# A change to a kernel

A Trainium2 kernel in raw Bass. Each change is traced through the code before it is run; then its result is given, and at the end why.

## The inputs

From the reference program:

~~~python
D_MODEL = 1024
BATCH = 1
SEQ = 256
DEPTH = 2
EXPAND = 2
WIDTH = EXPAND * D_MODEL
HEAD_DIM = 128
A_HEADS = WIDTH // HEAD_DIM
B_HEADS = WIDTH // HEAD_DIM
N_A = DEPTH // 2
N_B = DEPTH - N_A
CHUNK = 64
Q_BLOCK = 128
EPS = 1e-6
HEAD_DIM_2 = 64
A_HEADS_2 = 8
A_KV_HEADS = 2
A_WIDTH = A_HEADS_2 * HEAD_DIM_2
A_KV_WIDTH = A_KV_HEADS * HEAD_DIM_2
IDX_HEADS = 4
IDX_DIM = 64
IDX_SCALE = (IDX_HEADS * IDX_DIM) ** -0.5
TOPK_MAX = 256
POOL_WINDOWS = (2, 4, 8, 16)
POOL_GROUP = 128
POOL_WIDTH = POOL_GROUP * len(POOL_WINDOWS)
EVEN_MIX_WIDTH = A_WIDTH + POOL_WIDTH
EVEN_IN_COLS = A_WIDTH + 2 * A_KV_WIDTH + IDX_HEADS * IDX_DIM + IDX_DIM + IDX_HEADS + POOL_WIDTH
C_HEADS = 16
C_WIDTH = C_HEADS * HEAD_DIM_2
D_FF = -(-8 * D_MODEL // (3 * 256)) * 256
N_EVEN = (DEPTH + 1) // 2
N_ODD = DEPTH // 2
_drawn_inputs = setup_inputs
def setup_inputs(seed=0):
    out = dict(first_inputs(seed))
    for name, value in second_inputs(seed + 1).items():
        if name != "x":
            out[name + "_2"] = value
    return out
def setup_inputs(seed=0):
    import zlib
    import numpy as np
    out = dict(_drawn_inputs(seed))
    spreads = {}
    factors = {'norm_g': 4.352,
     'a_onorm_g': 6.526,
     'kv_mod_b': 7.15,
     'kv_norm_g': 8.0,
     'kv_fb': 3.01,
     'k_norm_g': 8.0,
     'b_q_norm_g': 8.0,
     'ev_q_norm_g_2': 5.831,
     'ev_k_norm_g_2': 8.0,
     'norm_ffn_g_2': 5.614,
     'ev_pool_scale_2': 5.528}
    for name, (base, spread) in spreads.items():
        noise = np.random.default_rng([zlib.crc32(name.encode()), seed]).standard_normal(out[name].shape)
        drawn = base * np.exp(spread * noise) if base else spread * noise
        out[name] = __import__('jax').numpy.asarray(drawn.astype(out[name].dtype))
    for name, factor in factors.items():
        out[name] = (out[name] * factor).astype(out[name].dtype)
    return out
~~~

## The kernel

This version passes the check below. Parts that the changes do not touch are left out, as marked.

~~~python
from contextlib import ExitStack
import numpy as np
import concourse.bass as bass
from concourse import mybir
from concourse.alu_op_type import AluOpType as ALU
ACT = mybir.ActivationFunctionType
F32 = mybir.dt.float32
F32R = mybir.dt.float32r
I32 = mybir.dt.int32
X = mybir.AxisListType.X
P = 128
D = 1024
T = 256
NT = T // P
KD = D // P
W = 2048
HA = W // P
CHUNK = 64
NC = T // CHUNK
HALF = 512
# ... lines 21 to 30 left out
LOW = -3e38
NRAW = 3
PIECE = 2048
NSPLIT = 4
PART = PIECE // 2
ARRAY = 4096
S3 = P + T
Q0, Q1 = slice(0, P), slice(P, S3)
# ... lines 39 to 41 left out
def weight_pieces():
    pieces = [("mod", m, q) for m in range(4) for q in range(2)]
    mods = [(m, q) for m in range(4, 14) for q in range(2)]
    for n in range(32):
        pieces.append(("a_in", n))
# ... lines 47 to 58 stand in the diff
    pieces += [("ev_out", n) for n in range(4)]
    def ffn(layer):
        order = []
# ... lines 62 to 71 left out
def units():
    out = []
    def add(stage, engines):
        out.extend((stage, e) for e in engines)
# ... lines 76 to 78 left out
    add("a_q", "v" * 8)
    add("a_g", "a" * 8)
    add("norm1", "aaaa")
# ... lines 82 to 89 stand in the diff
    add("ev_v", "a")
    add("ev_q", "vv")
    add("ev_u", "aa")
# ... lines 93 to 102 left out
def build(nc, a, const, mask, out):
    PIECES = weight_pieces()
    AT = {t: n for n, t in enumerate(PIECES)}
    UNITS = units()
    FIRST = {}
    for n, (s, _) in enumerate(UNITS):
        FIRST.setdefault(s, n)
    with ExitStack() as ctx:
# ... lines 111 to 115 left out
        w_hi = sb("w_hi", [P, NSPLIT * PART], F32R)
        w_lo = sb("w_lo", [P, NSPLIT * PART], F32R)
        with nc.sbuf_tensor("act_f32", [P, 2, 16 * T], F32) as act_f32:
            pass
        act_hi = sb("act_hi", [P, 16, T], F32R)
        act_lo = sb("act_lo", [P, 16, T], F32R)
        f_parts = sb("f_parts", [48, T], F32R)
        f_pick = sb("f_pick", [48, HA], F32R)
        big = sb("big", [P, 5, ARRAY])
# ... lines 125 to 131 left out
        work = sb("work", [P, 3584])
        ident, ones, ones64 = cst[:, 0:128], cst[:, 128:256], cst[:, 256:384]
        neg_after, neg_ones = cst[:, 384:512], cst[:, 512:640]
        causal = cst[:, 640:1024]
# ... lines 136 to 140 left out
        SELF, KV = 0, KD
# ... lines 142 to 156 left out
        q_gain = small[:, 108:109]
        ev_q_gain = small[:, 109:110]
        eps_t = small[:, 110:111]
        row_max, row_neg = small[:, 112:116], small[:, 116:120]
        row_sum, row_inv = small[:, 120:124], small[:, 124:128]
# ... lines 162 to 164 left out
        cnt, rest = small[:, 208:209], small[:, 209:210]
        mod_tmp = small[:, 210:214]
        forget_b = small[0:HA, 214:215]
# ... lines 168 to 175 stand in the diff
        mod_summed = sem("mod_piece_summed")
        h_hi, h_lo, h_used = sem("h_hi_written"), sem("h_lo_written"), sem("keys_h_read")
        self_hi, self_lo = sem("self_h_hi_written"), sem("self_h_lo_written")
# ... lines 179 to 183 left out
        unit_ready = sem("unit_ready")
        unit_free = {"a": sem("unit_read_by_act"), "v": sem("unit_read_by_dve")}
        mod_cols, mod_read = sem("mod_cols_ready"), sem("mod_cols_read")
# ... lines 187 to 189 left out
        def before(engine, u):
            return sum(1 for _, e in UNITS[:u + 1] if e == engine)
# ... lines 192 to 202 left out
        for n, piece in enumerate(PIECES):
# ... lines 204 to 210 left out
            elif kind == "forget":
                src = by_k(slot(n)[:, 0:KD * HA]).rearrange("p k (a n) -> p k a n", a=1)
                add_half(n, src.to_broadcast([P, KD, 8, HA]), lambda v: v.rearrange("p (k a n) -> p k a n", k=KD, a=8))
            elif kind == "ev_small":
                w = by_k(slot(n)[:, 0:KD * 68])
                src = w[:, :, 0:HD2].rearrange("p k (a n) -> p k a n", a=1)
                add_half(n, src.to_broadcast([P, KD, 2, HD2]), lambda v: v.rearrange("p (k a n) -> p k a n", k=KD, a=2))
                add_half(n, w[:, :, 64:68], lambda v: by_k(v[:, 0:KD * 4]))
            elif kind == "ev_kv":
                w = by_k(slot(n))
                for g in range(2):
                    src = w[:, :, g * HD2:(g + 1) * HD2].rearrange("p k (a n) -> p k a n", a=1)
# ... lines 223 to 239 left out
        def half_flat(tensor, s):
            place = HALVES[s][1]
            return tensor[:, place * PART:(place + 1) * PART]
        def previous_in(s):
            return next((r for r in range(s - 1, -1, -1) if HALVES[r][1] == HALVES[s][1]), None)
        def wait_read(eng, stage, i):
            u = FIRST[stage] + i
            eng.wait_ge(unit_free[UNITS[u][1]], before(UNITS[u][1], u))
        half_use = {}
        unit_half = {}
# ... lines 250 to 262 left out
        def st(name):
            if name not in S:
                S[name] = sem(name)
            return S[name]
# ... lines 267 to 325 left out
        o_full = work[:, 3072:3584].rearrange("p (b t) -> p b t", b=2)
        h_full = work[:, 2560:3584].rearrange("p (b n) -> p b n", b=2)
        h_self = big[:, 4, NT * D:].rearrange("p (k t) -> p k t", k=KD)
        kN, v2_rows, qN, silu_g2 = grid(0), big[:, 1, :].rearrange("p (t n) -> p t n", t=NT), grid(2), grid(3)
        h_sq = work[:, 0:1024].rearrange("p (b n) -> p b n", b=2)
# ... lines 331 to 339 stand in the diff
        evki = big[:, 0, 2048:2304]
        evv = big[:, 0, 2304:2560].rearrange("p (t d) -> p t d", t=2)
        PAD = 16
        u_pad = big[:, 1, 0:4 * (PAD + T)].rearrange("p (g t) -> p g t", g=4)
        run_a = big[:, 1, 1088:1088 + PAD + T]
# ... lines 345 to 349 left out
        cut = big[:, 3, 1152:1152 + T]
# ... lines 351 to 369 left out
        def vector_rows(eng, vecs, rows, sem_):
            r = 0
            for name, n in vecs:
                src = a[name]
                if len(src.shape) == 2:
                    src = src.rearrange("a b -> (a b)")
                eng.dma_start(rows[r:r + n, :], src.rearrange("(r c) -> r c", c=P)).then_inc(sem_, 16)
                r += n
        @block.gpsimd
        def _(pool):
# ... lines 380 to 392 left out
            def split_output(i, full, done, freed, chunk):
                pool.wait_ge(done, i + 1)
                pool.tensor_copy(act_hi[:, chunk, :], full).then_inc(st("out_hi"), 1)
                outs[0] += 1
                pool.wait_ge(st("out_hi"), outs[0])
                pool.tensor_tensor(act_lo[:, chunk, :], full, act_hi[:, chunk, :].bitcast(F32), ALU.subtract)\
                    .then_inc(freed, 1)
# ... lines 400 to 404 left out
            for u in range(4):
                pair = slice(2 * u, 2 * u + 2)
                wait_read(pool, "norm1", u)
                pool.tensor_copy(act_hi[:, pair, :], h_self[:, pair, :]).then_inc(self_hi, 1)
                pool.wait_ge(self_hi, u + 1)
# ... lines 410 to 416 stand in the diff
            pool.wait_ge(st("fx_out"), HA)
            pool.memset(u_pad[:, :, 0:PAD], 0.0)
            pool.memset(run_a[:, 0:PAD], 0.0)
            link(pool.memset(run_b[:, 0:PAD], 0.0))
            for g in range(4):
                wait_read(pool, "ev_u", g // 2)
                u = u_pad[:, g, :]
                src, dst, spare = u, run_a, run_b
                step = 1
                for _ in range(g + 1):
                    link(pool.tensor_tensor(dst[:, PAD:], src[:, PAD:], src[:, PAD - step:PAD + T - step], ALU.add))
                    src, dst, spare = dst, spare, dst
# ... lines 429 to 450 left out
        def _(pe):
            unit = [0]
            def open_unit(stage):
                u = unit[0]
                assert UNITS[u][0] == stage, (u, UNITS[u], stage)
                if u >= 4:
                    pe.wait_ge(unit_free[UNITS[u - 4][1]], before(UNITS[u - 4][1], u - 4))
                unit[0] += 1
                return unit_bank(u)
            halves_used, y_count, half = [0], [0], [0]
            def used(s, ins=None):
                if ins is None:
                    half_use[s] = (unit_ready, unit[0])
                else:
                    halves_used[0] += 1
                    ins.then_inc(pe_used, 1)
                    half_use[s] = (pe_used, halves_used[0])
            def next_half(kind):
                s = half[0]
                assert PIECES[HALVES[s][0]][0] == kind, (PIECES[HALVES[s][0]], kind)
                half[0] += 1
                pe.wait_ge(hi_done, s + 1)
                return s
            def wait_lo(s):
                pe.wait_ge(lo_done, s + 1)
            def close_unit(ins, s):
                ins.then_inc(unit_ready, 1)
                unit_half[unit[0] - 1] = s
            def features(dst, s, base, fresh=None):
                wh, wl = by_k(half_flat(w_hi, s)), by_k(half_flat(w_lo, s))
                if fresh is not None:
                    if fresh < 2:
                        lo_sem, count = h_lo, 4 * fresh
                    else:
                        lo_sem, count = unit_free["v"], before("v", FIRST[f"norm{fresh}"]) - 1
# ... lines 486 to 492 left out
                    for k in range(KD):
                        if k % 2 == 0:
                            pe.wait_ge(lo_sem, count + k // 2 + 1)
# ... lines 496 to 504 left out
            def project_features(stage, kind, base, fresh=None):
                bank = open_unit(stage)
                s = next_half(kind)
                used(s, features(bank[:, 0:T], s, base, fresh))
                s = next_half(kind)
                close_unit(features(bank[:, T:2 * T], s, base), s)
                used(s)
            def project_tokens(stage, kind, base):
                banks = [open_unit(stage) for _ in range(NT)]
                for piece in range(2):
# ... lines 515 to 518 left out
                    wh = by_k(w_hi[:, place * PART:(place + 2) * PART])
                    wl = by_k(w_lo[:, place * PART:(place + 2) * PART])
                    out_cols = slice(piece * T, (piece + 1) * T)
                    for t in range(NT):
                        dst, tok = banks[t][:, out_cols], slice(t * P, (t + 1) * P)
# ... lines 524 to 530 left out
                        if piece == 1:
                            ins.then_inc(unit_ready, 1)
                            unit_half[unit[0] - 2 + t] = s2
                    if piece == 0:
                        used(s, ins)
                        half_use[s2] = half_use[s]
                    else:
                        used(s)
                        used(s2)
# ... lines 540 to 546 stand in the diff
                for group in ([[p] for p in parts] if last else [parts]):
                    for dst, tok, cols_ in group:
                        pe.matmul(dst, act_hi[:, chunk, tok], wh[:, cols_], start=first, stop=False)
                        pe.matmul(dst, act_lo[:, chunk, tok], wh[:, cols_], start=False, stop=False)
                    if not last:
                        wait_lo(s)
                    for dst, tok, cols_ in group:
                        ins = pe.matmul(dst, act_hi[:, chunk, tok], wl[:, cols_], start=False, stop=last)
                        if last:
                            ins.then_inc(y_ready, 1)
                if last:
                    y_count[0] += 4
                    half_use[s] = (y_ready, y_count[0])
# ... lines 560 to 565 stand in the diff
                        ready(k)
                    out_half(kind, base + k, k == 0, k == chunks - 1)
            def norm(j):
                first = unit[0]
                banks = [open_unit(f"norm{j}") for _ in range(4)]
                for t in range(NT):
                    for k in range(KD):
# ... lines 573 to 576 left out
                        if t == NT - 1 and k % 2 == 1:
                            ins.then_inc(unit_ready, 1)
                            unit_half[first + k // 2] = half[0] - 1
            def mod_columns(m):
                if m >= 2:
                    pe.wait_ge(mod_read, m - 1)
                bank = ps[:, 6 + m % 2, :]
                pe.wait_ge(mod_summed, 2 * (m + 1))
                if m in (4, 5, 14, 15):
                    ins = pe.matmul(bank, ones, acc[:, m % 2, :], start=True, stop=True)
                else:
                    for c in range(4):
                        ins = pe.matmul(bank[:, c:c + 1], acc[:, m % 2, c * P:(c + 1) * P], ones[:, 0:1],
                                        start=True, stop=True)
                ins.then_inc(mod_cols, 1)
            pe.wait_ge(c_in, 16)
            pe.wait_ge(ident_in, 16)
            pe.transpose(ps[:, 5, 0:KD], c_row, ident[0:KD, 0:KD]).then_inc(c_turned, 1)
# ... lines 595 to 597 left out
            mod_columns(0)
            mod_columns(1)
            mod_columns(2)
            mod_columns(3)
            norm(0)
# ... lines 603 to 609 stand in the diff
                    project_features(("a_f", "", "a_q", "a_g")[n // 8], "a_in", SELF, 0 if n == 0 else None)
                elif n % 2 == 1:
                    project_tokens("a_i", "a_in", SELF)
                for m in mod_end.get(("a_in", n), ()):
                    mod_columns(m)
                if n == 4:
                    pe.wait_ge(rows_b_in, 16 * (len(VEC_B) + 4))
                    pe.transpose(ps[:, 4, P:2 * P], vec_rows[1], ident).then_inc(rows_turned, 1)
# ... lines 618 to 663 left out
            pe.wait_ge(unit_free["a"], before("a", unit[0] - 1))
            pe.wait_ge(unit_free["v"], before("v", unit[0] - 1))
            pe.wait_ge(mod_read, 14)
# ... lines 667 to 677 left out
                    square_sums(i - 3)
            pe.wait_ge(st("o_used"), HA)
            out_project("a_out", HA, 0, lambda k: pe.wait_ge(st("ot_split"), k + 1))
# ... lines 681 to 695 stand in the diff
                    head_square_sums(ones, 7)
            bank = open_unit("forget")
            s = next_half("forget")
# ... lines 699 to 710 stand in the diff
                        if i >= 2:
                            pe.wait_ge(st(pre + "_max"), i - 1)
                        logits(i, ps[:, 4 + i % 2, :]).then_inc(st(pre + "_logits"), 1)
                    if 2 <= i < heads + 2:
                        h = i - 2
                        pe.wait_ge(st(pre + "_prob"), h + 1)
                        if h >= 2:
                            pe.wait_ge(st(pre + "_tcopied"), h - 1)
                        for b in range(3):
                            ins = pe.transpose(ps[:, 6 + h % 2, b * P:(b + 1) * P], prob[:, h % 3, b * P:(b + 1) * P], ident)
                        ins.then_inc(st(pre + "_turned"), 1)
                    if i >= 3:
# ... lines 723 to 754 stand in the diff
            bank = open_unit("ev_i")
            s = next_half("ev_small")
            used(s, features(bank[:, 0:T], s, SELF))
            s = next_half("ev_small")
            wh, wl = (by_k(half_flat(w, s)[:, 0:KD * 4]) for w in (w_hi, w_lo))
            wait_lo(s)
            for t in range(NT):
                dst, tok = bank[:, T + 4 * t:T + 4 * t + 4], slice(t * P, (t + 1) * P)
# ... lines 763 to 784 left out
            wh, wl = by_k(half_flat(w_hi, s)), by_k(half_flat(w_lo, s))
            wait_lo(s)
            for t in range(NT):
                dst, tok = bank[:, t * P:(t + 1) * P], slice(t * P, (t + 1) * P)
# ... lines 789 to 922 left out
        def _(act):
            def link(ins):
                then("act", act, ins)
            split = [0]
            def advance(upto):
                while split[0] <= min(upto, len(HALVES) - 1):
                    s = split[0]
                    n = HALVES[s][0]
                    wait_loaded(act, n)
                    for r in (s, s + 1) if isinstance(HALVES[s][3], tuple) and HALVES[s][3][1] == 0 else (s,):
                        if previous_in(r) is not None:
                            act.wait_ge(*half_use[previous_in(r)])
                    act.activation(half_view(w_hi, s), HALVES[s][2], ACT.Copy).then_inc(hi_done, 1)
                    split[0] += 1
# ... lines 937 to 1011 left out
            for u in range(8):
                bank = unit_of("a_g", u)
                if u == 0:
                    act.wait_ge(st("kin_ready"), 2 * HA)
                act.activation(silu_g[:, 2 * u:2 * u + 2, :], bank.rearrange("p (h t) -> p h t", h=2), ACT.Silu)\
                    .then_inc(unit_free["a"], 1)
            ln_exp_tables()
            advance(unit_half[FIRST["a_g"] + 7] + NSPLIT)
            def o_scale(h):
# ... lines 1021 to 1023 left out
                link(act.activation(o_r[:, h % 2, :], ps[:, 2 + h % 2, T:2 * T], ACT.Ln,
                                    scale=1.0 / P, bias=eps_t))
                act.activation(o_r[:, h % 2, :], o_r[:, h % 2, :], ACT.Exp, scale=-0.5).then_inc(st("orstd_ready"), 1)
            for i in range(HA + 4):
                if i < HA:
# ... lines 1029 to 1031 left out
                    act.activation(kst_sb[:, i % 2, :, :], ps[:, 6 + i % 2, 0:T].rearrange(
                        "p (t k) -> p t k", t=2), ACT.Copy).then_inc(st("kst_copied"), 1)
# ... lines 1034 to 1043 left out
            for u in range(4):
                act.wait_ge(h_used, u + 1)
                scaled(h_self[:, 2 * u, :], 1, 2 * u, scale1, shift1)
                scaled(h_self[:, 2 * u + 1, :], 1, 2 * u + 1, scale1, shift1).then_inc(unit_free["a"], 1)
            count = [0]
            normed_units = [("k", i) for i in range(8)] + [("q", i) for i in range(8)] + [
                ("ev_k", 0), ("ev_q", 0), ("ev_q", 1)]
            def square_unit(stage, i):
                n = count[0]
                bank = unit_of(stage, i)
                if n >= 2:
                    act.wait_ge(st("hssq_ready"), n - 1)
                act.activation(h_sq[:, n % 2, :], bank, ACT.Square).then_inc(st("hsq_ready"), 1)
                count[0] += 1
            def scale_unit(n, size):
# ... lines 1059 to 1065 stand in the diff
                if i >= 1:
                    scale_unit(i - 1, P)
            for u in range(8):
                bank = unit_of("v", u)
                act.activation(v2_rows[:, u % 2, (u // 2) * HALF:(u // 2 + 1) * HALF], bank, ACT.Copy)\
                    .then_inc(unit_free["a"], 1)
                if u == 1:
                    scale_unit(7, P)
            bank = unit_of("forget", 0)
            act.wait_ge(fb_in, 16)
            act.wait_ge(st("f_min"), 1)
# ... lines 1077 to 1087 stand in the diff
                    .then_inc(unit_free["a"], 1)
            def softmax_heads(pre, heads):
                for i in range(heads + 2):
                    if i < heads:
                        act.wait_ge(st(pre + "_max"), i + 1)
                        if i >= 3:
                            act.wait_ge(st(pre + "_turned"), i - 2)
                        for t, q in enumerate((Q0, Q1)):
                            c = 2 * (i % 2) + t
                            ins = act.activation(prob[:, i % 3, q], lg[:, i % 2, q], ACT.Exp,
                                                 bias=row_neg[:, c:c + 1], accum_out=row_sum[:, c:c + 1])
                            if t == 1:
                                ins.then_inc(st(pre + "_exp"), 1)
                    if i >= 2:
                        h = i - 2
                        act.wait_ge(st(pre + "_turned"), h + 1)
                        if h >= 2:
                            act.wait_ge(st(pre + "_o"), h - 1)
# ... lines 1106 to 1113 stand in the diff
            act.activation(evqi, bank.rearrange("p (c t) -> p c t", c=2), ACT.Copy).then_inc(unit_free["a"], 1)
            bank = unit_of("ev_i", 1)
            act.activation(evki, bank[:, 0:T], ACT.Copy)
            act.activation(w_idx, bank[:, T:T + 8], ACT.Copy, scale=float((HIDX * HD2) ** -0.5))\
                .then_inc(unit_free["a"], 1)
            for h in range(HIDX):
# ... lines 1120 to 1122 left out
                act.activation(relu_s[:, h % 2, :], ps[:, 4 + h, 0:S3], ACT.Relu).then_inc(st("ev_relu"), 1)
            square_unit("ev_k", 0)
            bank = unit_of("ev_v", 0)
            act.activation(evv, bank[:, 0:T].rearrange("p (t d) -> p t d", t=2), ACT.Copy).then_inc(unit_free["a"], 1)
# ... lines 1127 to 1130 left out
            for u in range(2):
                bank = unit_of("ev_u", u)
                act.activation(u_pad[:, 2 * u:2 * u + 2, PAD:], bank.rearrange("p (g t) -> p g t", g=2), ACT.Copy)\
                    .then_inc(unit_free["a"], 1)
# ... lines 1135 to 1149 left out
            for u in range(4):
                bank = unit_of("od_q", u)
                act.activation(odq[:, 2 * u:2 * u + 2, :], bank.rearrange("p (h t) -> p h t", h=2), ACT.Copy,
                               scale=float(HD2 ** -0.5)).then_inc(unit_free["a"], 1)
            for u in (0, 2):
                bank = unit_of("od_v", u)
                act.activation(odv[:, 0, (u // 2) * HALF:(u // 2 + 1) * HALF], bank, ACT.Copy)\
                    .then_inc(unit_free["a"], 1)
# ... lines 1158 to 1177 left out
        def _(dve):
            def link(ins):
                then("dve", dve, ins)
            split, piece_at = [0], [8]
            def advance(upto):
                while split[0] <= min(upto, len(HALVES) - 1):
                    s = split[0]
                    while piece_at[0] < HALVES[s][0]:
                        piece = PIECES[piece_at[0]]
                        piece_at[0] += 1
                        if piece[0] == "mod":
                            mod_sum(piece[1], piece[2])
                            if piece[2] == 1 and piece[1] not in (4, 14):
                                mod_take(piece[1] - 1)
                    dve.wait_ge(hi_done, s + 1)
                    dve.tensor_tensor(half_view(w_lo, s), HALVES[s][2], half_view(w_hi, s).bitcast(F32),
                                      ALU.subtract).then_inc(lo_done, 1)
                    split[0] += 1
            def unit_of(stage, i):
                u = FIRST[stage] + i
                advance(unit_half[u] + NSPLIT - 1)
                dve.wait_ge(unit_ready, u + 1)
                return unit_bank(u)
            def normalize(j):
                for t in range(NT):
                    dve.wait_ge(rstd_done, 2 * j + t + 1)
                    for n in range(2):
                        sl = slice(n * HALF, (n + 1) * HALF)
                        dve.tensor_scalar(xn[:, t, sl], x[:, t, sl], rstd[:, t:t + 1], None, ALU.mult).then_inc(xn_done, 1)
            def norm(j, base, scale, shift):
                if j > 0:
                    normalize(j)
                for u in range(4):
# ... lines 1211 to 1214 left out
                    if shift is None:
# ... lines 1216 to 1220 left out
                        ins.then_inc(unit_free["v"], 1)
# ... lines 1222 to 1229 left out
                    dve.tensor_tensor(act_lo[:, base + 2 * u:base + 2 * u + 2, :],
                                      h_full[:, b, :].rearrange("p (k t) -> p k t", k=2),
                                      act_hi[:, base + 2 * u:base + 2 * u + 2, :].bitcast(F32),
                                      ALU.subtract).then_inc(h_lo, 1)
                    dve.wait_ge(h_lo, lo_n)
            def add_y(j, gated_):
                for t in range(NT):
# ... lines 1237 to 1243 stand in the diff
                        dve.tensor_tensor(x[:, t, sl], x[:, t, sl], src, ALU.add).then_inc(x_done, 1)
            mb = col["mod_b"]
            dest = {0: (shift0, 0, mb, 0, None), 1: (shift0, 4, mb, 4, None),
# ... lines 1247 to 1269 left out
            def mod_take(m):
                dve.wait_ge(mod_cols, m + 1)
                bank = ps[:, 6 + m % 2, :]
                if m in (4, 5, 14, 15):
                    dve.wait_ge(gate_b_in, 16 if m < 14 else 32)
                    sl = slice((m % 2) * HALF, (m % 2 + 1) * HALF)
                    dve.tensor_tensor(gate[:, sl], gate[:, sl], bank, ALU.add).then_inc(mod_read, 1)
                    return
                dst, c, bias, b, gain = dest[m]
                if gain is None:
                    dve.tensor_tensor(dst[:, c:c + 4], bank[:, 0:4], bias[:, b:b + 4], ALU.add).then_inc(mod_read, 1)
                else:
                    link(dve.scalar_tensor_tensor(out=mod_tmp, in0=bank[:, 0:4], scalar=1.0, in1=bias[:, b:b + 4],
                                                  op0=ALU.add, op1=ALU.add))
                    dve.tensor_tensor(dst[:, c:c + 4], mod_tmp, gain, ALU.mult).then_inc(mod_read, 1)
                dve.wait_ge(mod_read, m + 1)
# ... lines 1286 to 1341 left out
            for u in range(8):
# ... lines 1343 to 1346 left out
                dve.tensor_tensor(q_dec[:, sl, :], bank.rearrange("p (h t) -> p h t", h=2), q_dec[:, sl, :], ALU.mult)\
                    .then_inc(unit_free["v"], 1)
            advance(unit_half[FIRST["a_g"] + 7] + NSPLIT - 1)
            mod_take(13)
            dve.wait_ge(unit_free["a"], before("a", FIRST["a_g"] + 7))
            def o_out(h):
# ... lines 1353 to 1355 left out
                dve.scalar_tensor_tensor(out=o_tmp, in0=ps[:, 2 + h % 2, 0:T], scalar=col["a_onorm_g"][:, h:h + 1],
                                         in1=o_r[:, h % 2, :], op0=ALU.mult, op1=ALU.mult).then_inc(st("o_used"), 1)
# ... lines 1358 to 1360 left out
                dve.tensor_tensor(o_full[:, h % 2, :], o_tmp, silu_g[:, h, :], ALU.mult).then_inc(st("ot_ready"), 1)
# ... lines 1362 to 1383 left out
                    ins.then_inc(st("state_saved"), 1)
            advance(first_half[AT[("kv", 0)]] + 1)
            add_y(0, True)
# ... lines 1387 to 1393 stand in the diff
                dve.wait_ge(st("hrstd_ready"), n + 1)
                dve.scalar_tensor_tensor(out=dst, in0=bank.rearrange("p (h t) -> p h t", h=2), scalar=gain,
                                         in1=h_r[:, n % 2, :].rearrange("p (h t) -> p h t", h=2),
                                         op0=ALU.mult, op1=ALU.mult).then_inc(unit_free["v"], 1)
# ... lines 1398 to 1401 left out
            dve.tensor_scalar(f_b, bank[0:HA, 0:T], forget_b, 0.0, ALU.add, ALU.min).then_inc(st("f_min"), 1)
            dve.wait_ge(st("f_ln"), 1)
            link(dve.tensor_tensor(f_b, f_a, f_b, ALU.subtract))
            dve.nop().then_inc(unit_free["v"], 1)
            dve.tensor_copy(f_pick[0:32, :], ident[0:32, 0:HA])
            dve.tensor_copy(f_pick[32:48, :], ident[32:48, 32:48])
            dve.memset(f_parts[0:32, :].bitcast(F32), 0.0)
            link(dve.tensor_tensor_scan(neg_f, f_b, f_b, 0.0, ALU.add, ALU.max))
# ... lines 1410 to 1419 stand in the diff
                    if i < heads:
                        dve.wait_ge(st(pre + "_logits"), i + 1)
                        if i >= 2:
                            dve.wait_ge(st(pre + "_exp"), i - 1)
                        c = 2 * (i % 2)
                        for t, q in enumerate((Q0, Q1)):
                            ins = dve.tensor_tensor_reduce(out=lg[:, i % 2, q], in0=ps[:, 4 + i % 2, q], in1=bias[:, q],
                                                           scale=1.0, scalar=LOW, op0=ALU.add, op1=ALU.max,
                                                           accum_out=row_max[:, c + t:c + t + 1])
                        link(ins)
                        dve.tensor_scalar(row_neg[:, c:c + 2], row_max[:, c:c + 2], -1.0, None, ALU.mult)\
                            .then_inc(st(pre + "_max"), 1)
                    if 1 <= i < heads + 1:
                        h = i - 1
                        c = 2 * (h % 2)
                        dve.wait_ge(st(pre + "_exp"), h + 1)
                        link(dve.reciprocal(row_inv[:, c:c + 2], row_sum[:, c:c + 2]))
                        for t, q in enumerate((Q0, Q1)):
                            ins = dve.tensor_scalar(prob[:, h % 3, q], prob[:, h % 3, q], row_inv[:, c + t:c + t + 1],
                                                    None, ALU.mult)
                        ins.then_inc(st(pre + "_prob"), 1)
                    if i >= 4:
                        output(i - 4)
            def fox_out(h):
# ... lines 1444 to 1452 stand in the diff
            e = unit_half[FIRST["ev_i"] + 1] + NSPLIT
            advance(e - 1)
# ... lines 1455 to 1467 left out
            def choose(q, n, ahead):
                src = score[:, q]
                for r in range(TOPK // 8):
# ... lines 1471 to 1473 left out
                    if r < TOPK // 8 - 1:
                        link(dve.match_replace(out=cut[:, 0:n], in_to_replace=top8, in_values=src, imm_value=LOW))
                        src = cut[:, 0:n]
# ... lines 1477 to 1491 left out
            def ds_out(h):
                if h % 2 == 1:
# ... lines 1494 to 1496 left out
                    dve.tensor_copy(o_full[:, (h // 2) % 2, :], ps[:, (h // 2) % 2, 0:T]).then_inc(st("ds_out"), 1)
# ... lines 1498 to 1559 left out
    ident = np.eye(P)
    ones = np.ones((P, P))
# ... lines 1562 to 1564 left out
    causal = np.concatenate([t0, np.zeros((P, P)), t0], axis=1)
    go = np.broadcast_to((np.arange(T) % CHUNK != 0).astype(float), (P, T))
    count = np.concatenate([1.0 / np.minimum(np.arange(1, 17), w) for w in (2, 4, 8, 16)])
    count = np.broadcast_to(count, (P, 64))
# ... lines 1569 to 1592 left out
~~~

## The check

Each version is built for the chip and then run in the instruction-level simulator with its race detector on. The run must end, and the outputs must be finite and agree with the reference within bounds. A version can fail by a data race, a semaphore race, a deadlock, NaN or inf, wrong values, a read of memory that it has not written, or a refusal by the build. The simulator fills memory that was never written with NaN and refuses most reads of bytes that still belong to an earlier tile.

## Change 1, to the kernel above

~~~diff
--- before.py
+++ after.py
@@ -47,12 +47,12 @@
         if (1 <= n < 8 or n in (16, 18, 19, 21, 22, 23) or n >= 24) and mods:
             pieces.append(("mod", *mods.pop(0)))
     pieces += [("a_out", n) for n in range(8)]
-    pieces += [("kv", n) for n in range(16)] + [("forget", 0)]
     mods = [(m, q) for m in (14, 15) for q in range(2)]
     for n in range(16):
-        pieces.append(("b_in", n))
-        if n % 3 and mods:
+        pieces.append(("kv", n))
+        if 1 <= n <= 4:
             pieces.append(("mod", *mods.pop(0)))
+    pieces += [("forget", 0)] + [("b_in", n) for n in (*range(8, 16), *range(8))]
     pieces += [("b_out", n) for n in range(8)]
     pieces += [("ev_qi", 0), ("ev_small", 0), ("ev_kv", 0), ("ev_q", 0), ("ev_q", 1), ("ev_u", 0), ("ev_u", 1),
                ("pool_w", 0)]
@@ -82,8 +82,8 @@
     add("k", "v" * 8)
     add("v", "a" * 8)
     add("forget", "v")
+    add("g", "a" * 8)
     add("q", "v" * 8)
-    add("g", "a" * 8)
     add("norm2", "vvvv")
     add("ev_i", "aa")
     add("ev_k", "v")
@@ -168,8 +168,12 @@
         ps = ctx.enter_context(nc.psum_tensor("ps", [P, 8, HALF], F32))
         def unit_bank(u):
             return ps[:, u % 4, :]
-        def y_bank(t, n):
-            return ps[:, 4 + 2 * t + n, :]
+        def fox_chunk(h):
+            return (KD + h) % HA
+        def square_bank(n):
+            return ps[:, 4 if 8 <= n < 16 else 4 + n % 2, :]
+        def y_bank(j, t, n):
+            return ps[:, (0 if j == 1 else 4) + 2 * t + n, :]
         loaded = [sem(f"raw{s}_loaded") for s in range(NRAW)]
         hi_done, lo_done = sem("half_hi_written"), sem("half_lo_written")
         pe_used = sem("half_used_by_pe")
@@ -331,9 +335,9 @@
         h_r = work[:, 1024:2048].rearrange("p (b n) -> p b n", b=2)
         f_a, f_b = work[0:HA, 2048:2048 + T], work[0:HA, 2304:2304 + T]
         neg_f = work[0:HA, 2688:2688 + T]
-        lg = work[:, 0:2 * S3].rearrange("p (b n) -> p b n", b=2)
-        prob = work[:, 768:768 + 3 * S3].rearrange("p (b n) -> p b n", b=3)
-        probT = work[:, 1920:1920 + 2 * S3].rearrange("p (b n) -> p b n", b=2)
+        lg = big[:, 4, 0:2 * S3].rearrange("p (b n) -> p b n", b=2)
+        prob = big[:, 4, 768:768 + 3 * S3].rearrange("p (b n) -> p b n", b=3)
+        probT = work[:, 2048:2048 + 2 * S3].rearrange("p (b n) -> p b n", b=2)
         evq = big[:, 0, 0:1024].rearrange("p (c t) -> p c t", c=4)
         evk = big[:, 0, 1024:1536].rearrange("p (g t) -> p g t", g=2)
         evqi = big[:, 0, 1536:2048].rearrange("p (c t) -> p c t", c=2)
@@ -410,7 +414,9 @@
                 pool.tensor_tensor(act_lo[:, pair, :], h_self[:, pair, :], act_hi[:, pair, :].bitcast(F32),
                                    ALU.subtract).then_inc(self_lo, 1)
             for h in range(HA):
-                split_output(h, o_full[:, h % 2, :], st("fx_out"), st("fx_split"), h)
+                if h == KD:
+                    pool.wait_ge(unit_ready, FIRST["q"] + 8)
+                split_output(h, o_full[:, h % 2, :], st("fx_out"), st("fx_split"), fox_chunk(h))
             def link(ins):
                 then("pool", pool, ins)
             chain["pool"] = 1
@@ -540,7 +546,7 @@
             def out_half(kind, chunk, first, last):
                 s = next_half(kind)
                 wh, wl = half_flat(w_hi, s), half_flat(w_lo, s)
-                parts = [(y_bank(t, n), slice(t * P, (t + 1) * P), slice(n * HALF, (n + 1) * HALF))
+                parts = [(y_bank(y_count[0] // 4, t, n), slice(t * P, (t + 1) * P), slice(n * HALF, (n + 1) * HALF))
                          for t in range(NT) for n in range(2)]
                 if last:
                     wait_lo(s)
@@ -560,6 +566,17 @@
                 else:
                     used(s, ins)
                 return s
+            def out_parts(s, chunk, banks, first):
+                wh, wl = half_flat(w_hi, s), half_flat(w_lo, s)
+                parts = [(y_bank(y_count[0] // 4, p // 2, p % 2), slice(p // 2 * P, (p // 2 + 1) * P),
+                          slice(p % 2 * HALF, (p % 2 + 1) * HALF)) for p in banks]
+                for dst, tok, cols_ in parts:
+                    pe.matmul(dst, act_hi[:, chunk, tok], wh[:, cols_], start=first, stop=False)
+                    pe.matmul(dst, act_lo[:, chunk, tok], wh[:, cols_], start=False, stop=False)
+                wait_lo(s)
+                for dst, tok, cols_ in parts:
+                    ins = pe.matmul(dst, act_hi[:, chunk, tok], wl[:, cols_], start=False, stop=False)
+                return ins
             def out_project(kind, chunks, base, ready=None):
                 for k in range(chunks):
                     if ready is not None:
@@ -603,7 +620,7 @@
             mod_end = {}
             for n, piece in enumerate(PIECES):
                 if piece[0] == "mod" and piece[1] >= 4 and piece[2] == 1:
-                    k = next(r for r in PIECES[n:] if r[0] in ("a_in", "b_in"))
+                    k = next(r for r in PIECES[n:] if r[0] in ("a_in", "kv"))
                     mod_end.setdefault(k, []).append(piece[1])
             for n in range(32):
                 if n // 8 != 1:
@@ -681,15 +698,19 @@
             norm(1)
             def head_square_sums(mat, count):
                 pe.wait_ge(st("hsq_ready"), count + 1)
-                if count >= 2:
+                if 8 <= count < 16:
+                    pe.wait_ge(st("hrstd_ready"), count)
+                elif count >= 2:
                     pe.wait_ge(st("hrstd_ready"), count - 1)
-                pe.matmul(ps[:, 4 + count % 2, :], mat, h_sq[:, count % 2, :], start=True, stop=True)\
+                pe.matmul(square_bank(count), mat, h_sq[:, count % 2, :], start=True, stop=True)\
                     .then_inc(st("hssq_ready"), 1)
             pe.wait_ge(x_done, 4)
             for n in range(8):
                 project_features("k", "kv", KV, 1 if n == 0 else None)
                 if n >= 1:
                     head_square_sums(ones, n - 1)
+                for m in mod_end.get(("kv", n), ()):
+                    mod_columns(m)
             for n in range(4):
                 project_tokens("v", "kv", KV)
                 if n == 0:
@@ -699,12 +720,8 @@
             close_unit(features(bank[:, 0:T], s, KV), s)
             used(s)
             pe.wait_ge(self_lo, 4)
-            for n in range(16):
-                project_features("q" if n < 8 else "g", "b_in", SELF)
-                if 1 <= n <= 8:
-                    head_square_sums(ones, 8 + n - 1)
-                for m in mod_end.get(("b_in", n), ()):
-                    mod_columns(m)
+            for n in range(8):
+                project_features("g", "b_in", SELF)
             def softmax_heads(pre, heads, logits, pv):
                 for i in range(heads + 3):
                     if i < heads:
@@ -723,32 +740,80 @@
                         h = i - 3
                         pe.wait_ge(st(pre + "_tcopied"), h + 1)
                         pv(h)
-            def fox_logits(h, bank):
+            def fox_logits(h):
                 if h % 2 == 0:
                     wait_read(pe, "q", h // 2)
                 if h == 0:
                     pe.wait_ge(st("nf_ready"), 1)
+                    pe.wait_ge(st("hrstd_ready"), 8)
+                if h >= 1:
+                    pe.wait_ge(st("fx_max"), h)
+                bank = ps[:, 5, :]
                 pick = f_pick[:, h:h + 1].to_broadcast([48, P])
                 for t in range(NT):
                     o = bank[:, P * t:P * t + P * (t + 1)]
                     pe.matmul(o, qN[:, h, t * P:(t + 1) * P], kN[:, h, 0:P * (t + 1)], start=True, stop=False)
                     ins = pe.matmul(o, pick, f_parts[:, 0:P * (t + 1)], start=False, stop=True)
-                return ins
+                ins.then_inc(st("fx_logits"), 1)
+            def fox_turn(h):
+                if h == 0:
+                    pe.wait_ge(mod_read, 16)
+                pe.wait_ge(st("fx_prob"), h + 1)
+                if h >= 1:
+                    pe.wait_ge(st("fx_tcopied"), h)
+                for b in range(3):
+                    ins = pe.transpose(ps[:, 6, b * P:(b + 1) * P], prob[:, h % 3, b * P:(b + 1) * P], ident)
+                ins.then_inc(st("fx_turned"), 1)
             def fox_pv(h):
-                if h >= 2:
-                    pe.wait_ge(st("fx_out"), h - 1)
-                bank = ps[:, h % 2, :]
+                pe.wait_ge(st("fx_tcopied"), h + 1)
+                if h == 0:
+                    wait_read(pe, "v", 7)
+                if h >= 1:
+                    pe.wait_ge(st("fx_out"), h)
+                bank = ps[:, 7, :]
                 vh = lambda s: v2_rows[:, s, h * P:(h + 1) * P]
                 pe.matmul(bank[:, 0:P], vh(0), probT[:, h % 2, 0:P], start=True, stop=True)
                 pe.matmul(bank[:, P:T], vh(0), probT[:, h % 2, P:2 * P], start=True, stop=False)
                 pe.matmul(bank[:, P:T], vh(1), probT[:, h % 2, 2 * P:3 * P], start=False, stop=True)\
                     .then_inc(st("fx_o"), 1)
-            pe.wait_ge(unit_free["a"], before("a", unit[0] - 1))
-            pe.wait_ge(unit_free["v"], before("v", unit[0] - 1))
-            pe.wait_ge(mod_read, 16)
-            pe.wait_ge(st("hrstd_ready"), 16)
-            softmax_heads("fx", HA, fox_logits, fox_pv)
-            out_project("b_out", HA, 0, lambda k: pe.wait_ge(st("fx_split"), k + 1))
+            late = []
+            for i in range(HA + 5):
+                if i >= 3 and i % 2 == 1 and i <= 17:
+                    head_square_sums(ones, 8 + (i - 3) // 2)
+                if 5 <= i:
+                    fox_turn(i - 5)
+                if 4 <= i < HA + 4:
+                    fox_logits(i - 4)
+                if i < HA:
+                    s = next_half("b_in")
+                    if i % 2 == 0:
+                        bank = open_unit("q")
+                        used(s, features(bank[:, 0:T], s, SELF))
+                    else:
+                        close_unit(features(bank[:, T:2 * T], s, SELF), s)
+                        used(s)
+                elif i < HA + 2:
+                    spare = (unit[0] - 1) % 4
+                    if i == HA:
+                        wait_read(pe, "q", 6)
+                        pe.wait_ge(unit_free["a"], before("a", unit[0] - 1))
+                    s = next_half("b_out")
+                    pe.wait_ge(st("fx_split"), i - HA + 1)
+                    out_parts(s, fox_chunk(i - HA), [p for p in range(4) if p != spare], i == HA)
+                    late.append(s)
+                else:
+                    if late:
+                        wait_read(pe, "q", 7)
+                        for k, s in enumerate(late):
+                            used(s, out_parts(s, fox_chunk(k), [spare], k == 0))
+                        late = []
+                    pe.wait_ge(st("fx_split"), i - HA + 1)
+                    out_half("b_out", fox_chunk(i - HA), False, False)
+                if i >= 5:
+                    fox_pv(i - 5)
+            for k in range(5, HA):
+                pe.wait_ge(st("fx_split"), k + 1)
+                out_half("b_out", fox_chunk(k), False, k == HA - 1)
             norm(2)
             count = 16
             project_features("ev_i", "ev_qi", SELF, 2)
@@ -1059,7 +1124,7 @@
                 act.wait_ge(st("hssq_ready"), n + 1)
                 if n >= 2:
                     wait_read(act, *normed_units[n - 2])
-                link(act.activation(h_r[:, n % 2, :], ps[:, 4 + n % 2, :], ACT.Ln, scale=1.0 / size, bias=eps_t))
+                link(act.activation(h_r[:, n % 2, :], square_bank(n), ACT.Ln, scale=1.0 / size, bias=eps_t))
                 act.activation(h_r[:, n % 2, :], h_r[:, n % 2, :], ACT.Exp, scale=-0.5).then_inc(st("hrstd_ready"), 1)
             for i in range(8):
                 square_unit("k", i)
@@ -1077,11 +1142,6 @@
             link(act.activation(f_a, bank[0:HA, 0:T], ACT.Abs, bias=forget_b))
             link(act.activation(f_a, f_a, ACT.Exp, scale=-1.0))
             act.activation(f_a, f_a, ACT.Ln, bias=1.0).then_inc(st("f_ln"), 1)
-            for i in range(8):
-                square_unit("q", i)
-                if i >= 1:
-                    scale_unit(8 + i - 1, P)
-            scale_unit(15, P)
             for u in range(8):
                 bank = unit_of("g", u)
                 act.activation(silu_g2[:, 2 * u:2 * u + 2, :], bank.rearrange("p (h t) -> p h t", h=2), ACT.Silu)\
@@ -1106,8 +1166,29 @@
                         act.activation(probT[:, h % 2, :], ps[:, 6 + h % 2, 0:S3], ACT.Copy)\
                             .then_inc(st(pre + "_tcopied"), 1)
             ln_exp_tables()
-            advance(unit_half[FIRST["g"] + 7] + NSPLIT)
-            softmax_heads("fx", HA)
+            advance(unit_half[FIRST["g"] + 7] + NSPLIT - 1)
+            for i in range(HA + 5):
+                if i >= 2 and i % 2 == 0 and i <= 16:
+                    square_unit("q", (i - 2) // 2)
+                if i >= 3 and i % 2 == 1 and i <= 17:
+                    scale_unit(8 + (i - 3) // 2, P)
+                if i >= 5:
+                    h = i - 5
+                    act.wait_ge(st("fx_turned"), h + 1)
+                    if h >= 2:
+                        act.wait_ge(st("fx_o"), h - 1)
+                    act.activation(probT[:, h % 2, :], ps[:, 6, 0:S3], ACT.Copy).then_inc(st("fx_tcopied"), 1)
+                if 4 <= i < HA + 4:
+                    h = i - 4
+                    act.wait_ge(st("fx_max"), h + 1)
+                    if h >= 3:
+                        act.wait_ge(st("fx_turned"), h - 2)
+                    for t, q in enumerate((Q0, Q1)):
+                        c = 2 * (h % 2) + t
+                        ins = act.activation(prob[:, h % 3, q], lg[:, h % 2, q], ACT.Exp,
+                                             bias=row_neg[:, c:c + 1], accum_out=row_sum[:, c:c + 1])
+                    ins.then_inc(st("fx_exp"), 1)
+                advance(unit_half[FIRST["g"] + 7] + NSPLIT + min(i, HA - 1))
             advance(first_half[AT[("ev_qi", 0)]] + 1)
             norm(2, SELF, col["norm_mix_g_2"][:, 0:8])
             bank = unit_of("ev_i", 0)
@@ -1237,7 +1318,7 @@
                     for n in range(2):
                         sl = slice(n * HALF, (n + 1) * HALF)
                         dve.wait_ge(y_ready, 4 * j + 2 * t + n + 1)
-                        src = y_bank(t, n)
+                        src = y_bank(j, t, n)
                         if gated_:
                             link(dve.tensor_tensor(acc[:, n, :], src, gate[:, sl], ALU.mult))
                             src = acc[:, n, :]
@@ -1387,7 +1468,7 @@
             norm(1, KV, scale_kv, shift_kv)
             def normed(stage, i, n, dst, gain):
                 bank = unit_of(stage, i)
-                if n < 7 or 8 <= n < 15:
+                if n < 7:
                     advance(unit_half[FIRST[stage] + i] + NSPLIT + 1)
                 if n == 7:
                     advance(unit_half[FIRST["v"] + 1])
@@ -1410,10 +1491,10 @@
             link(dve.tensor_copy(f_parts[0:HA, :], neg_f))
             dve.tensor_tensor(f_parts[32:48, :], neg_f, f_parts[0:HA, :].bitcast(F32), ALU.subtract)\
                 .then_inc(st("nf_ready"), 1)
-            for i in range(8):
-                normed("q", i, 8 + i, qN[:, 2 * i:2 * i + 2, :], q_gain)
-            advance(unit_half[FIRST["g"] + 7])
             mod_take(15)
+            last_g = unit_half[FIRST["g"] + 7]
+            for u in range(8):
+                advance(unit_half[FIRST["g"] + u] + NSPLIT - 1)
             dve.wait_ge(unit_free["a"], before("a", FIRST["g"] + 7))
             def softmax_heads(pre, heads, bias, output):
                 for i in range(heads + 4):
@@ -1444,9 +1525,43 @@
                 dve.wait_ge(st("fx_o"), h + 1)
                 if h >= 2:
                     dve.wait_ge(st("fx_split"), h - 1)
-                dve.tensor_tensor(o_full[:, h % 2, :], ps[:, h % 2, 0:T], silu_g2[:, h, :], ALU.mult)\
+                dve.tensor_tensor(o_full[:, h % 2, :], ps[:, 7, 0:T], silu_g2[:, h, :], ALU.mult)\
                     .then_inc(st("fx_out"), 1)
-            softmax_heads("fx", HA, causal, fox_out)
+            for i in range(HA + 6):
+                if i >= 6:
+                    fox_out(i - 6)
+                if 4 <= i < HA + 4:
+                    h = i - 4
+                    c = 2 * (h % 2)
+                    dve.wait_ge(st("fx_logits"), h + 1)
+                    if h >= 2:
+                        dve.wait_ge(st("fx_exp"), h - 1)
+                    for t, q in enumerate((Q0, Q1)):
+                        ins = dve.tensor_tensor_reduce(out=lg[:, h % 2, q], in0=ps[:, 5, q], in1=causal[:, q],
+                                                       scale=1.0, scalar=LOW, op0=ALU.add, op1=ALU.max,
+                                                       accum_out=row_max[:, c + t:c + t + 1])
+                    link(ins)
+                    dve.tensor_scalar(row_neg[:, c:c + 2], row_max[:, c:c + 2], -1.0, None, ALU.mult)\
+                        .then_inc(st("fx_max"), 1)
+                if i < HA + 5:
+                    advance(last_g + NSPLIT - 1 + min(i, HA))
+                if i >= 3 and i % 2 == 1 and i <= 17:
+                    n = (i - 3) // 2
+                    bank = unit_bank(FIRST["q"] + n)
+                    dve.wait_ge(st("hrstd_ready"), 8 + n + 1)
+                    dve.scalar_tensor_tensor(
+                        out=qN[:, 2 * n:2 * n + 2, :], in0=bank.rearrange("p (h t) -> p h t", h=2), scalar=q_gain,
+                        in1=h_r[:, n % 2, :].rearrange("p (h t) -> p h t", h=2), op0=ALU.mult, op1=ALU.mult)\
+                        .then_inc(unit_free["v"], 1)
+                if 4 <= i < HA + 4:
+                    h = i - 4
+                    c = 2 * (h % 2)
+                    dve.wait_ge(st("fx_exp"), h + 1)
+                    link(dve.reciprocal(row_inv[:, c:c + 2], row_sum[:, c:c + 2]))
+                    for t, q in enumerate((Q0, Q1)):
+                        ins = dve.tensor_scalar(prob[:, h % 3, q], prob[:, h % 3, q], row_inv[:, c + t:c + t + 1],
+                                                None, ALU.mult)
+                    ins.then_inc(st("fx_prob"), 1)
             advance(first_half[AT[("ev_qi", 0)]] + 1)
             add_y(1, True)
             norm(2, SELF, col["norm_mix_g_2"][:, 0:8], None)
~~~

### Trace

1. The diff, hunk by hunk.
- `weight_pieces`: mods 14 and 15 move among kv 1 to 4. The order becomes kv, forget, b_in 8..15 (g), b_in 0..7 (q), b_out.
- `units`: g before q.
- Banks: `fox_chunk`, `square_bank`, and `y_bank(j, t, n)`, with banks 0..3 for j=1.
- SBUF: `lg` and `prob` move to `big[:, 4, 0:1920]`, `probT` to `work[:, 2048:2816]`.
- Pool: fox outputs go to chunks 8..15, then 0..7, with a wait on `unit_ready`.
- PE: `out_parts`, `mod_end` keyed on kv, square sums in bank 4, and one loop interleaving q, fox and the start of b_out.
- ACT: q squaring and the fox softmax merge into one loop with its own `advance`.
- DVE: `y_bank(j, ...)`, `mod_take(15)` moved, and one fox loop with its own `advance`.

2. Mods. (14,1) stands before kv 3 and (15,1) before kv 5, so `mod_columns(14)` follows k unit 3 and `mod_columns(15)` follows unit 5. Does DVE block too early in `mod_take(14)`? Relative to kv 0, `normed("k", 2)` advances to half 5+5=10, the first half of kv 5. Halves 0..9 have their low parts by then, so PE can run k3 (halves 6, 7), square sum 2 and mod column 14. `mod_cols` reaches 15 and DVE resumes. Column 15 needs `mod_read` 14, already given. The load of the second gate bias is in lines left out.

3. SBUF overlaps. `probT` covers `f_a`, `f_b` and part of `neg_f`. Its first write needs `fx_turned` 1, which needs `fx_prob` 1, hence logits 0, hence `nf_ready`, incremented by the instruction that last reads `neg_f`. That closes it. `h_sq` and `h_r` in `work[:, 0:2048]` no longer meet `lg` or `prob`. `h_self` begins at `big[:, 4, 2048]`, beyond 1920.

4. PSUM banks. Squares 8..15 use bank 4, and count n waits `hrstd_ready` n, so the prior `Ln` read has ended. Logits use bank 5 after `hrstd_ready` 8, which covers square 7. Turns use bank 6 after `mod_read` 16, and pv uses bank 7 with `fx_out` h before rewriting. Can norm(2) overwrite y banks 0..3 still being read? In `add_y` the gated product is the PSUM read, and it is inside `link(...)`; the normalization follows it on DVE. The transposes' wait for it is in omitted lines.

5. `out_parts`. At i=16 the spare bank is that of q unit 7. The other three hold q 4..6, covered by `wait_read(pe, "q", 6)`. Each bank receives `start=True` only on its first chunk: three at i=16, the spare at i=18 after `wait_read(pe, "q", 7)`. Parts p map to bank p since `y_count[0] // 4` is 1. The sums are sound.

6. Pool gate. Split 8 waits for all eight q units, closed at PE i=15. DVE `fox_out(10)` waits `fx_split` 9, and PE issues the last q projection before `fox_pv(10)` in that trip. No cycle there, and the SELF chunks are read before overwrite.

7. Half counts in the merged loop. Let G be `unit_half[FIRST["g"] + 7]`, the last g half. PE takes one half per trip: i=0 takes G+1, i=7 takes G+8, i=15 takes G+16. Then b_out takes G+17 at i=16, G+18 at i=17, G+19 at i=18, G+20 at i=19, G+21 at i=20.

8. Who writes the low parts? Before the loop DVE reaches G+3. Inside it, `advance(last_g + NSPLIT - 1 + min(i, HA))` gives G+3 at i=0, G+10 at i=7, G+18 at i=15 and G+19 at i=16. For i=17..20 the cap leaves it at G+19. `advance` is inclusive, so `lo_done` stands at G+20. The q scaling uses `unit_bank`, not `unit_of`, so it advances nothing more. `fox_out` contains no advance.

9. Does PE need more than that before the DVE loop ends? At PE i=18 chunk 2 uses G+19 and passes; then `fox_pv(13)` makes `fx_o` 14. At i=19 PE issues `fox_turn(14)`, `fox_logits(15)`, then `out_half("b_out", fox_chunk(3), False, False)` on G+20. With `last` false, that helper runs the high-part products and then `wait_lo(s)`, requiring `lo_done` G+21. Only after it comes `fox_pv(14)`.

10. Can DVE reach G+20 first? At DVE i=19 it runs `fox_out(13)` (`fx_o` 14, available), the maxima of head 15 and its probabilities. At i=20 its first instruction is `fox_out(14)`, whose `dve.wait_ge(st("fx_o"), h + 1)` needs 15. The fifteenth increment comes from `fox_pv(14)`, behind PE's `wait_lo`. The conversion of G+20 is after the loop, in `advance(first_half[AT[("ev_qi", 0)]] + 1)`. PE waits for DVE's low half, DVE waits for PE's head 14.

11. Could ACT or Pool break the ring? ACT's own cap is G+4+15=G+19; `square_unit("q", 7)` may carry it to G+20, as its `unit_of` is not printed. That would satisfy only `hi_done`; if it does not, PE stops even sooner, on the same half. Neither ACT nor Pool increments `lo_done` or `fx_o` in the printed lines. The numbering is independent of omitted values: `next_half` advances by exactly one and G comes from `close_unit`. The Trainium skill describes a hang as an unsatisfiable set of semaphore waits; this is one.

12. Weighing. Banks, overlaps and accumulation starts hold as printed. The step 10 cycle depends on no timing: earlier heads can finish, but heads 14 and 15 cannot pass. The forecast is a deadlock in the tail of the fox loop.

Verdict before the run: it deadlocks (chance of passing: 4 in 100).

### Result

The version deadlocked.

~~~text
DeadlockException: Deadlock detected!
simulate(): machine quiescent with 36 timeline(s) still parked — deadlock:
  core 0 I-10049: parked on SemWait { wait: SyncWait { sync_type: semaphore, id: 104, ant_name: Some("half_lo_written"), wait_mode: sem_ge_imm, wait_value: Some(149), wait_reg: None }, receive_overhead_ns: 0 }
  core 0 I-11330: parked on SemWait { wait: SyncWait { sync_type: semaphore, id: 172, ant_name: Some("fx_turned"), wait_mode: sem_ge_imm, wait_value: Some(16), wait_reg: None }, receive_overhead_ns: 4 }
  core 0 I-13838: parked on SemWait { wait: SyncWait { sync_type: semaphore, id: 174, ant_name: Some("fx_o"), wait_mode: sem_ge_imm, wait_value: Some(15), wait_reg: None }, receive_overhead_ns: 11 }
  core 0 I-208: parked on SemWait { wait: SyncWait { sync_type: semaphore, id: 175, ant_name: Some("fx_out"), wait_mode: sem_ge_imm, wait_value: Some(15), wait_reg: None }, receive_overhead_ns: 35 }
[cut]
~~~

## Trying a fix

Step 10 found a ring on this half: "half_lo_written" 149 makes G 128 and the half G+20; DVE holds at "fx_o" 15, Pool at "fx_out" 15, ACT at "fx_turned" 16. The message is cut. G+21 meets the same cap, so both converters need two more halves.

~~~diff
--- before.py
+++ after.py
@@ -1189,5 +1189,5 @@
                                              bias=row_neg[:, c:c + 1], accum_out=row_sum[:, c:c + 1])
                     ins.then_inc(st("fx_exp"), 1)
-                advance(unit_half[FIRST["g"] + 7] + NSPLIT + min(i, HA - 1))
+                advance(unit_half[FIRST["g"] + 7] + NSPLIT + min(i, HA + 1))
             advance(first_half[AT[("ev_qi", 0)]] + 1)
             norm(2, SELF, col["norm_mix_g_2"][:, 0:8])
@@ -1545,5 +1545,5 @@
                         .then_inc(st("fx_max"), 1)
                 if i < HA + 5:
-                    advance(last_g + NSPLIT - 1 + min(i, HA))
+                    advance(last_g + NSPLIT - 1 + min(i, HA + 2))
                 if i >= 3 and i % 2 == 1 and i <= 17:
                     n = (i - 3) // 2
~~~

DVE now writes G+20 at i=17 and G+21 at i=18, before heads 14 and 15 block it. ACT writes G+21 at i=17, after head 13's exponentials; it waits for PE's delayed use of G+17 at i=18, whose inputs are already supplied, so no new ring appears. The main risk is a race or wrong value later, in bank or buffer reuse that the deadlock hid. Chance of passing: 80 in 100.

The patched version passed the check.

The run confirms that the wait cycle is gone and that no second fault shows in the simulator (not run on a chip). The patch cures the fault and gives up none of the interleaving; neither hunk was tested alone. That ACT's wait for G+21 is on the use of G+17 rests on the places of the halves, which are set in lines left out.

## Why change 1 failed

The rule comes from the code: an in-order stream cannot pass an unmet wait, so a conversion must not stand behind a wait that its consumer meets only after using that conversion. Before the change, `softmax_heads("fx", ...)` issued every `fox_pv` before `out_project("b_out", ...)`, so DVE could leave its loop and convert the b_out halves. The hang page of the Trainium skill lists unsatisfiable semaphore waits, so a chip would hang too (not run).

The trace in hindsight. The forecast was right. Steps 8 to 10 decided it, and they hold.

Step 11 left open whether ACT's unprinted `unit_of` reaches G+20. The printed part of the message does not settle it. Step 2 left the second gate bias load and step 4 the wait before norm(2) to omitted lines; the patched version passes in the simulator with these lines unchanged, which settles nothing about the chip.

To carry over. When a loop on one engine consumes a buffer half per trip, compare the last trips' half index with the capped `advance` of each producing engine, and check whether the missing conversion lies behind a wait that the same consumer meets only after using that half.
